# A change to a kernel

A Trainium2 kernel in raw Bass. Each change is traced through the code before it is run; then its result is given, and at the end why.

## The inputs

From the reference program:

~~~python
D_MODEL = 1024
BATCH = 1
SEQ = 1024
DEPTH = 2
CTX_LEN = 256
GRID_W = 64
NORM_EPS = 1e-6
N_MOD = 6
MIX_WIDTH = D_MODEL
SC_WIDTH = MIX_WIDTH // 2
SC_CONV = 3
SC_PAD_LEFT = 1
GLA_HEADS = 4
GLA_VALUE = MIX_WIDTH // 2
GLA_DV = GLA_VALUE // GLA_HEADS
GLA_DK = GLA_DV // 2
GLA_KEY = GLA_HEADS * GLA_DK
GLA_RANK = 16
GLA_TAU = 16.0
GLA_CHUNK = 64
EVEN_SIZES = (SC_WIDTH, SC_WIDTH, SC_WIDTH, GLA_KEY, GLA_VALUE)
EVEN_KV_SIZES = (GLA_KEY, GLA_VALUE, GLA_RANK, GLA_RANK)
EVEN_KV_START = 3 * SC_WIDTH + GLA_KEY + GLA_VALUE
EVEN_IN = EVEN_KV_START + GLA_KEY + GLA_VALUE + 2 * GLA_RANK
EVEN_OUT = SC_WIDTH + GLA_VALUE
LRU_WIDTH = MIX_WIDTH // 2
LRU_HEADS = 4
LRU_HEAD_DIM = LRU_WIDTH // LRU_HEADS
LRU_CONV = 4
LRU_PAD_LEFT = 2
LRU_C = 8.0
SG_WIDTH = MIX_WIDTH // 2
SG_GROUPS = 4
SG_GROUP_DIM = SG_WIDTH // SG_GROUPS
SG_CHUNK = 128
ODD_SIZES = (LRU_WIDTH, LRU_WIDTH, SG_WIDTH, SG_WIDTH)
ODD_IN = 2 * LRU_WIDTH + 2 * SG_WIDTH
N_EXPERTS = 16
~~~

The reference program's inputs, by name, type and shape:

~~~text
x: float32 [1, 1024, 1024]
c: float32 [1, 1024]
ctx: float32 [1, 256, 1024]
c_ctx: float32 [1024]
ada_w: float32 [2, 1024, 6144]
ada_b: float32 [2, 6144]
norm_mix_g: float32 [2, 1024]
norm_ffn_g: float32 [2, 1024]
norm_final_g: float32 [1024]
ev_w_in: float32 [1, 1024, 3104]
ev_conv_w: float32 [1, 3, 512]
ev_conv_b: float32 [1, 512]
ev_decay_up: float32 [1, 2, 16, 256]
ev_decay_b: float32 [1, 2, 256]
ev_norm_g: float32 [1, 512]
ev_w_out: float32 [1, 1024, 1024]
od_w_in: float32 [1, 1024, 2048]
od_conv_w: float32 [1, 4, 512]
od_conv_b: float32 [1, 512]
od_gate_a_w: float32 [1, 2, 4, 128, 128]
od_gate_a_b: float32 [1, 2, 512]
od_gate_x_w: float32 [1, 2, 4, 128, 128]
od_gate_x_b: float32 [1, 2, 512]
od_lambda: float32 [1, 2, 512]
od_sg_norm_g: float32 [1, 512]
od_sg_w: float32 [1, 4, 128, 128]
od_sg_b: float32 [1, 4, 128]
od_w_out: float32 [1, 1024, 1024]
moe_router: float32 [2, 1024, 16]
moe_w_gate: float32 [2, 16, 1024, 1024]
moe_w_up: float32 [2, 16, 1024, 1024]
moe_w_down: float32 [2, 16, 1024, 1024]
~~~

## The kernel

This version passes the check below. Parts that the changes do not touch are left out, as marked.

~~~python
from contextlib import ExitStack
import concourse.bass as bass
from concourse import mybir
F32 = mybir.dt.float32
F32R = mybir.dt.float32r
U32 = mybir.dt.uint32
ALU = mybir.AluOpType
ACT = mybir.ActivationFunctionType
AXX = mybir.AxisListType.X
P = 128
D = 1024
KC = D // P
# ... lines 13 to 15 left out
T = NT * P
LAT = TL * P
CTX = TC * P
BANK = 512
# ... lines 20 to 28 left out
NE = 16
CAPL = 2 * LAT // NE
CAPC = 2 * CTX // NE
# ... lines 32 to 44 left out
def build(nc, I, out):
    ctx = ExitStack()
    with ctx:
# ... lines 48 to 55 left out
        ident = sb("ident", P)
# ... lines 57 to 62 left out
        bc, bc_r = sb_twice("bc", 4 * D)
# ... lines 64 to 84 left out
        gcolT = sb("gcolT", 48)
# ... lines 86 to 89 left out
        R_C, R_Cr = sb_twice("R_C", KC * T)
# ... lines 91 to 119 left out
        XB = [R_W[:, 8192 + D * i:8192 + D * (i + 1)] for i in range(2)]
# ... lines 121 to 123 left out
        cathi = [R_Mr[:, 12288 + D * i:12288 + D * (i + 1)].rearrange("p (k t) -> p k t", k=KC) for i in range(2)]
        hN = [[region[:, a + D * i:a + D * (i + 1)].rearrange("p (k t) -> p k t", k=KC) for i in range(2)]
# ... lines 126 to 141 left out
        uS = [R_H[:, 8192:9216], R_H[:, 9216:10240], R_C[:, 8192:9216], R_C[:, 9216:10240]]
        affT = R_M[:, 14336:14336 + LAT // 2]
        raw = [R_M[:, UNIT * s:UNIT * (s + 1)] for s in range(7)] + [R_H[:, 0:UNIT]]
        wlo = [R_Hr[:, UNIT * s:UNIT * (s + 1)] for s in range(1, 5)]
        whi = [R_Wr[:, UNIT * s:UNIT * (s + 1)] for s in range(4)]
        xhi = [bc_r[:, D * i:D * (i + 1)].rearrange("p (k t) -> p k t", k=KC) for i in range(2)]
        hidh = R_Mr[:, 14336:15360].rearrange("p (k t) -> p k t", k=KC)
        xT = [R_C[:, 1280 * i:1280 * (i + 1)].rearrange("p (k c) -> p k c", k=KC) for i in range(2)]
        hidT = R_C[:, 2560:3840].rearrange("p (k c) -> p k c", k=KC)
        xlo = [R_Cr[:, 1280 * i:1280 * (i + 1)].rearrange("p (k c) -> p k c", k=KC) for i in range(2)]
        hidlo = R_Cr[:, 2560:3840].rearrange("p (k c) -> p k c", k=KC)
        xg = R_C[:, 3840:4864]
        xgc = R_C[:, 4864:5888]
        tmc = R_C[:, 5888:6400]
        silx = R_C[:, 6400:6912]
        hidc = R_C[:, 6912:7424]
        outc = R_C[:, 7424:8448]
        tkv = R_C[:, 9472:9600]
        tki = R_C[:, 9600:9728].bitcast(U32)
        tmo = R_C[:, 8448:9472]
        sil, hid, eout = XB[0], XB[1], XN
        FB = [R_M[:, D * t:D * (t + 1)] for t in range(TL)]
        ps = ctx.enter_context(nc.psum_tensor("ps", [P, 8, BANK], F32))
        def wide(s, n):
            return ps[:, 3 * s:3 * s + 3, :].rearrange("p b n -> p (b n)")[:, 0:n]
        xres = nc.dram_tensor("xres", [T, D], F32).ap()
        spill = nc.dram_tensor("spill", [P, KC * T], F32).ap()
        xnd = nc.dram_tensor("xnd", [T, D], F32).ap()
        gate_dram = nc.dram_tensor("gate_dram", [6, D], F32).ap()
# ... lines 171 to 295 left out
        raw_slot_loaded = [sem(f"raw_slot_loaded{i}") for i in range(8)]
        unit_high_done = sem("unit_high_done")
        unit_low_done = sem("unit_low_done")
        expert_unit_used = sem("expert_unit_used")
        context_matrix_done = sem("context_matrix_done")
# ... lines 301 to 314 left out
        context_gate_half_copied = sem("context_gate_half_copied")
        context_gate_summed = sem("context_gate_summed")
        context_silu_done = sem("context_silu_done")
        context_up_half_copied = sem("context_up_half_copied")
        context_up_summed = sem("context_up_summed")
        context_down_half_copied = sem("context_down_half_copied")
        context_down_summed = sem("context_down_summed")
        hidden_transposed = sem("hidden_transposed")
        hidden_low_done = sem("hidden_low_done")
        hidden_high_done = sem("hidden_high_done")
        expert_rows_done = sem("expert_rows_done")
        context_expert_rows_done = sem("context_expert_rows_done")
        rows_scattered = sem("rows_scattered")
        context_rows_scattered = sem("context_rows_scattered")
# ... lines 329 to 388 left out
        for i, (name, _, _) in enumerate(units):
# ... lines 390 to 397 left out
        def ada(pe, i):
# ... lines 399 to 401 left out
            if i < N_FIRST:
                w = ada_slot[i % 7]
                pe.wait_ge(raw_slot_loaded[i % 7], 16 * (i // 7 + 1))
# ... lines 405 to 433 left out
        def norm_transposes(pe, n, bank, last):
            pe.wait_ge(tile_normed, n + 1)
            if last is not None:
                pe.wait_ge(h_written_by_vector, last + 1)
                pe.wait_ge(h_written_by_scalar, last + 1)
# ... lines 439 to 448 left out
        def job(pe, j, u, beside=None):
# ... lines 450 to 454 left out
            for part, (c0, cn) in enumerate(SPLIT):
# ... lines 456 to 462 left out
                if part < 2 and beside is not None:
                    what, at = gap_ada(beside, part)
# ... lines 465 to 487 left out
        def v_tile(pe, x, t, s):
            vh, vl = pair_of(high_at, s), pair_of(raw_at, s)
            o = ps[:, 6 + x % 2, 0:256].rearrange("p (u n) -> p u n", u=2)
            for k in range(KC):
                xh, xl = tokens_of(R_Hr, k, t * P, P), tokens_of(R_Cr, k, t * P, P)
# ... lines 493 to 496 left out
        def pe_start(pe):
# ... lines 498 to 500 left out
            pe.transpose(ps[:, 7, P:P + 96], adab_row[0:96, :], ident[0:96, 0:96]).then_inc(vectors_transposed, 1)
# ... lines 502 to 628 left out
        def pe_wout(pe, l):
# ... lines 630 to 640 left out
            for i in range(nt + 3):
                if i < nt:
# ... lines 643 to 651 left out
                    for k in range(KC):
# ... lines 653 to 657 left out
                        for c in range(2):
                            o, cs = ps[:, 4 + 2 * (i % 2) + c, :], slice(c * BANK, (c + 1) * BANK)
                            xh, xl = cathi[i % 2][:, k, :], catlo[l][:, k, i * P:(i + 1) * P]
# ... lines 661 to 682 left out
                if i >= 3:
# ... lines 684 to 687 left out
                    pe.transpose(ps[0:NE, 3, 0:P], sm[:, 32 * (t % 2):32 * (t % 2) + NE], ident[:, :]).then_inc(affinities_transposed, 1)
# ... lines 689 to 691 left out
            pe.transpose(ps[:, 3, 0:ne], tkf[0:ne, :], ident[0:ne, 0:ne]).then_inc(ranked_transposed, 1)
# ... lines 693 to 702 left out
        def act_blocks(act, n, l, t, bank):
# ... lines 704 to 706 left out
            for k in range(KC // 2, KC):
                sc_, sh_ = columns(l, 1, k, t)
# ... lines 709 to 711 left out
        def dve_blocks(dve, n, l, t, bank):
# ... lines 713 to 715 left out
            for k in range(KC // 2):
                sc_, sh_ = columns(l, 1, k, t)
# ... lines 718 to 721 left out
        def act_normed_out(act, n, t, bank):
            act.wait_ge(normed_transposed, n + 1)
            nc.scalar.copy(tile_of(R_C, 4, t), ps[:, bank + 1, :].rearrange("p (k t) -> p k t", k=4)).then_inc(
                h_written_by_scalar, 1)
        def dve_normed_out(dve, n, t, bank):
            dve.wait_ge(normed_transposed, n + 1)
            nc.vector.tensor_copy(tile_of(R_C, 0, t), ps[:, bank, :].rearrange("p (k t) -> p k t", k=4)).then_inc(
                h_written_by_vector, 1)
        MODULATED = [(c0, cn, k) for c0, cn in SPLIT for k in range(KC)]
        def act_h_high(act, l, n0):
# ... lines 732 to 735 left out
            for c0, cn, k in MODULATED:
                sc_, sh_ = columns(l, 0, k, c0 // P)
                nc.scalar.activation(tokens_of(R_Hr, k, c0, cn), tokens_of(R_C, k, c0, cn), ACT.Identity,
                                     bias=sh_, scale=sc_).then_inc(h_high_done, 1)
        def dve_h_low(dve, own, l):
            done = len(MODULATED) * l
            last = None
            for i, (c0, cn, k) in enumerate(MODULATED):
                sc_, sh_ = columns(l, 0, k, c0 // P)
                x = tokens_of(R_C, k, c0, cn)
                dve.wait_ge(h_high_done, done + i + 1)
                full = own.mark(nc.vector.tensor_scalar(x, x, sc_, sh_, ALU.mult, ALU.add))
                if last is not None:
                    dve_h_rest(dve, *last)
                last = (full, c0, cn, k)
            dve_h_rest(dve, *last)
        def dve_h_rest(dve, full, c0, cn, k):
            dve.wait_ge(vector_own, full)
            nc.vector.tensor_tensor(tokens_of(R_Cr, k, c0, cn), tokens_of(R_C, k, c0, cn), tokens_of(R_Hr, k, c0, cn),
                                    ALU.subtract).then_inc(h_low_done, 1)
        def act_weight_high(act, u):
            act.wait_ge(unit_loaded[slot_of[u]], 16 * n_in_slot[u])
            nc.scalar.copy(whigh[slot_of[u]], wraw[slot_of[u]]).then_inc(weight_high_done, 1)
# ... lines 759 to 778 left out
        def dve_ada_columns(dve, a):
# ... lines 780 to 784 left out
            for w in range(2):
                src = columns_.rearrange("p (j q r) -> p r q j", j=4, q=4)[:, w]
# ... lines 787 to 823 left out
        def dve_decay_in(dve, pd):
            j = job_at[("dec", pd, False)]
            dve.wait_ge(job_done, j + 1)
            nc.vector.tensor_scalar(BX[:, pd, :], wide(j % 2, T), vcol[:, VEC["decay_b"] + pd:VEC["decay_b"] + pd + 1],
                                    None, ALU.add).then_inc(job_emptied_by_vector, 1)
# ... lines 829 to 1020 left out
        def load_gate_rows(sp, l):
            sp.wait_ge(gate_rows_stored, 64 if l == 0 else 96)
            for m, (l_, row, _, _) in enumerate(GATE_ROWS):
                if l_ == l:
                    sp.dma_start(bc[:, row * D:(row + 1) * D], gate_dram[m].partition_broadcast(P)).then_inc(gate_rows_loaded, 16)
# ... lines 1026 to 1029 left out
        def act_weights_high(act, l, c):
# ... lines 1031 to 1039 left out
            nc.scalar.copy(whi_out[:, 2 * c:2 * c + 2, :], wout[:, 2 * c:2 * c + 2, :]).then_inc(wout_high_done, 1)
# ... lines 1041 to 1066 left out
        def dve_wout(dve, own, l):
# ... lines 1068 to 1075 left out
            for i in range(nt + 3):
                if i + 1 < nt:
                    dve_tile_low(dve, l, i + 1)
                if i < nt:
# ... lines 1080 to 1085 left out
                    nc.vector.tensor_tensor(XB[n % 2], XB[n % 2], y, ALU.add).then_inc(residual_added, 1)
# ... lines 1087 to 1119 left out
            first, diff, v2, i2 = sm[:, 0:NE], sm[:, NE:2 * NE], sm[:, 2 * NE:3 * NE], sm[:, 3 * NE:4 * NE]
# ... lines 1121 to 1131 left out
        def act_wout(act, own, l):
# ... lines 1133 to 1140 left out
            for i in range(nt + 3):
# ... lines 1142 to 1145 left out
                if 2 <= i <= nt + 1:
# ... lines 1147 to 1149 left out
                    nc.scalar.copy(logit_parts[:, :], ps[:, 2, 0:P]).then_inc(logit_parts_copied, 1)
# ... lines 1151 to 1164 left out
        def sp_wout(sp, l):
# ... lines 1166 to 1185 left out
            sl, sc_ = (x_rows, c_rows) if l == 0 else (xres, xres)
            if l == 1:
                sp.wait_ge(spatial_gate_applied, TL + 4)
            for i in range(nt + 1):
                if i < nt:
# ... lines 1191 to 1196 left out
                    sp.dma_start(XB[n % 2], tok_tile(sl, sc_, i)).then_inc(tile_loaded[n % 2], 16)
# ... lines 1198 to 1221 left out
        def first_unit(l, m, e, odd):
            if isinstance(e, int) and e == 0 and m < 2:
                return 12 * NE * l + 4 * m, 4 * m
            if isinstance(e, int) and e == NE - 1 and m == 2:
                return 12 * NE * (l + 1) - 4, 4
            return 12 * NE * l + 12 * e + (-4, 0, 16)[m], (0 if odd else 4, 4 if odd else 0, 4 if odd else 0)[m]
        def loads_before(l, m, e2, odd):
            if isinstance(e2, int) and e2 == 0 and not odd and m < 2:
                return 24 * l
            if isinstance(e2, int) and e2 == NE // 2 - 1 and odd and m == 2:
                return 24 * l + 23
            return 24 * l + 3 * e2 + (((-1, 0, 2), (1, 1, 3))[odd][m])
        def matrix_order(e2, odd, l):
            e = 2 * e2 + odd
            steps = [] if isinstance(e, int) and e == NE else [(0, e, e2, odd), (1, e, e2, odd)]
            if not (isinstance(e, int) and e == 0):
                steps.append((2, e - 1, e2 if odd else e2 - 1, 1 - odd))
            return steps
        def moe_steps(eng, step):
            step(0, 0)
            step(0, 1)
            with eng.Fori(1, NE // 2 - 1) as e2:
                step(e2, 0)
                step(e2, 1)
            step(NE // 2 - 1, 0)
            step(NE // 2 - 1, 1)
        def units_done(l, m, e):
            return first_unit(l, m, e, 0)[0] + 4
        def matrix_number(m, e):
            if isinstance(e, int) and e == 0 and m < 2:
                return m
# ... lines 1253 to 1258 stand in the diff
        def sp_moe(sp, l):
            n0 = NE * l
            w = [I[x].rearrange("l e (j k p) n -> (l e j) p k n", j=4, p=P)
                 for x in ("moe_w_gate", "moe_w_up", "moe_w_down")]
            def load(m, e, e2, odd):
                u, slot = first_unit(l, m, e, odd)
                for j in range(4):
                    if isinstance(u, int) and u + j < 12 * NE * l + 6:
                        continue
# ... lines 1268 to 1278 stand in the diff
            if l == 1:
                sp.dma_start(bc[:, 3 * D:4 * D], I["norm_final_g"].partition_broadcast(P)).then_inc(odd_weights_loaded, 16)
            def step(e2, odd):
                for m in matrix_order(e2, odd, l):
                    load(*m)
            moe_steps(sp, step)
            load(2, NE - 1, NE // 2 - 1, 1)
        def pe_moe(pe, l):
            n0 = NE * l
            C = CAPC if l == 0 else 0
            def unit(m, e, e2, odd, j, lo, hi, bank):
                u, slot = first_unit(l, m, e, odd)
                pe.wait_ge(unit_high_done, u + j + 1)
                pe.wait_ge(unit_low_done, u + j + 1)
                wh, wl = (x[j].rearrange("p (k n) -> p k n", k=2) for x in (whi, wlo))
                for kk in range(2):
                    k = 2 * j + kk
                    for c in range(2):
                        o, cs = ps[:, bank + c, :], slice(c * BANK, (c + 1) * BANK)
                        pe.matmul(o, hi[:, k, :], wh[:, kk, cs], start=(k == 0), stop=False)
# ... lines 1299 to 1307 stand in the diff
                            q = 2 * kk + c
# ... lines 1309 to 1315 stand in the diff
                                       ident[:, :])
                if C:
# ... lines 1318 to 1347 stand in the diff
                        if not first:
# ... lines 1349 to 1372 stand in the diff
                                       ident[:, :])
                if C:
# ... lines 1375 to 1390 stand in the diff
            def high(m, e, e2, odd, j):
                u, slot = first_unit(l, m, e, odd)
                first_ada = (2, 1, 1, 1, 1, 1, 1, 0)[slot + j]
                act.wait_ge(raw_slot_loaded[slot + j], 16 * (loads_before(l, m, e2, odd) + 1 + first_ada))
                if not (isinstance(u, int) and u + j < 4):
                    act.wait_ge(expert_unit_used, u + j - 3)
                nc.scalar.copy(whi[j], raw[slot + j]).then_inc(unit_high_done, 1)
            def token_columns(n, par):
                x = xT[par]
                act.wait_ge(rows_transposed, n + 1)
                for k in range(KC // 2, KC):
                    sc_, sh_ = columns(l, 1, k, 0)
                    ins = nc.scalar.activation(x[:, k, 0:P], ps[:, 5, (k % 4) * P:(k % 4 + 1) * P], ACT.Identity,
                                               bias=sh_, scale=sc_)
                ins.then_inc(tokens_by_scalar, 1)
            def token_high(n, par):
# ... lines 1407 to 1419 stand in the diff
                n = n0 + e
                known = isinstance(e2, int)
                first, last = known and e == 0, known and e == NE - 1
                order_ = matrix_order(e2, odd, l)
# ... lines 1424 to 1429 stand in the diff
                if not last:
                    token_columns(n + 1, 1 - odd)
                high(*up, 2)
                act.wait_ge(expert_unit_used, units_done(l, 0, e))
                if not first:
                    act.wait_ge(hidden_done, n)
                nc.scalar.activation(sil, ps[:, 0:2, :].rearrange("p b n -> p (b n)"), ACT.Silu).then_inc(silu_done, 1)
                high(*up, 3)
                if C:
# ... lines 1439 to 1445 stand in the diff
                    act.wait_ge(context_gate_summed, n + 1)
                    nc.scalar.activation(silx[0:2 * C, :], silx[0:2 * C, :], ACT.Silu).then_inc(context_silu_done, 1)
                if not first:
                    for j in range(3):
# ... lines 1450 to 1464 stand in the diff
                act.wait_ge(tile_stored[0], 16 * (NT // 2))
            else:
                act.wait_ge(tile_stored[0], 16 * (NT // 2 + TL // 2))
            act.wait_ge(logits_done, NT if l == 0 else NT + TL)
            for j in range(3):
                high(0, 0, 0, 0, j)
            token_columns(n0, 0)
            token_high(n0, 0)
# ... lines 1473 to 1479 stand in the diff
            def low(m, e, e2, odd, j):
# ... lines 1481 to 1487 stand in the diff
                    sc_, sh_ = columns(l, 1, k, 0)
                    ins = nc.vector.tensor_scalar(x[:, k, 0:P], ps[:, 4, (k % 4) * P:(k % 4 + 1) * P], sc_, sh_,
# ... lines 1490 to 1496 stand in the diff
                dve.wait_ge(tokens_high_done, n + 1)
                x = xT[par][:, :, 0:P]
                nc.vector.tensor_tensor(xlo[par][:, :, 0:P], x, xhi[par], ALU.subtract).then_inc(tokens_low_done, 1)
            def result(e):
                n = n0 + e
                first = isinstance(e, int) and e == 0
                dve.wait_ge(expert_unit_used, units_done(l, 2, e))
                if not first:
                    dve.wait_ge(rows_scattered, n * 16)
# ... lines 1506 to 1523 stand in the diff
                known = isinstance(e2, int)
                first, last = known and e == 0, known and e == NE - 1
# ... lines 1526 to 1541 stand in the diff
                    for j in range(3):
                        low(*down, j)
                dve.wait_ge(expert_unit_used, units_done(l, 1, e))
                dve.wait_ge(silu_done, n + 1)
                if not first:
                    dve.wait_ge(hidden_transposed, n)
# ... lines 1548 to 1554 stand in the diff
                if not first:
                    low(*down, 3)
                for j in range(2 if last else 3):
# ... lines 1558 to 1571 stand in the diff
                dve.wait_ge(tile_stored[1], 16 * (NT // 2))
                dve.wait_ge(normed_stored, 16 * NT)
            else:
                dve.wait_ge(tile_stored[1], 16 * (NT // 2 + TL // 2))
# ... lines 1576 to 1587 stand in the diff
                at = spill[:, T * b:T * (b + 1)] if kind == "bg" else spill[:, T * (4 + b):T * (5 + b)]
                if kind == "bg":
                    pool.wait_ge(job_emptied_by_vector, emptied["dve"][j + 1])
                elif kind == "g":
                    pool.wait_ge(job_emptied_by_scalar, emptied["act"][j + 1])
                else:
                    continue
                pool.dma_start(at, TMP[2 + b % 2]).then_inc(spilled[b % 2], 16)
# ... lines 1596 to 1598 left out
            pool.dma_start(R_C[:, 4 * T:6 * T], spill[:, 4 * T:6 * T]).then_inc(features_reloaded, 16)
            pool.wait_ge(ada_unit_used, KC * (LATE[0] + 1))
            pool.wait_ge(features_reloaded, 16)
            pool.dma_start(R_C[:, 6 * T:8 * T], spill[:, 6 * T:8 * T]).then_inc(features_reloaded, 16)
            pool.wait_ge(features_reloaded, 32)
            pool.dma_start(R_C[:, 0:4 * T], spill[:, 0:4 * T]).then_inc(features_reloaded, 16)
        def pool_moe(pool, l):
            n0 = NE * l
            C = CAPC if l == 0 else 0
            def gather(count, first):
                n, e = count - 1, count - 1 - n0
                if not first:
                    pool.wait_ge(rows_gathered, n * 16)
                    pool.wait_ge(rows_transposed, n)
                pool.tensor_copy(gidx[:, 0:1], icolT[:, bass.ds(e, 1)]).then_inc(gather_index_set, 1)
                if C:
                    if not first:
                        pool.wait_ge(context_rows_gathered, n * 16)
                    pool.tensor_copy(gidx[0:C, 1:2], icolT[0:C, bass.ds(e + 32, 1)]).then_inc(context_gather_index_set, 1)
                pool.wait_ge(tokens_chosen, l + 1)
                pool.wait_ge(gather_index_set, count)
                pool.indirect_dma_start(out=xg, out_offset=None, in_=xnd,
                                        in_offset=bass.IndirectOffsetOnAxis(ap=gidx[:, 0:1], axis=0)).then_inc(rows_gathered, 16)
                if C:
                    pool.wait_ge(tokens_chosen, l + 1)
                    pool.wait_ge(context_gather_index_set, count)
                    pool.indirect_dma_start(out=xgc[0:C, :], out_offset=None, in_=xnd,
                                            in_offset=bass.IndirectOffsetOnAxis(ap=gidx[0:C, 1:2], axis=0)).then_inc(context_rows_gathered, 16)
            def scatter(count, first):
                n, e = count - 1, count - 1 - n0
                pool.wait_ge(expert_rows_done, count)
                if not first:
                    pool.wait_ge(rows_scattered, n * 16)
                    if C:
                        pool.wait_ge(context_rows_scattered, n * 16)
                pool.tensor_copy(gidx[:, 2:3], icolT[:, bass.ds(e, 1)]).then_inc(scatter_index_set, 1)
                if C:
                    pool.tensor_copy(gidx[0:C, 3:4], icolT[0:C, bass.ds(e + 32, 1)]).then_inc(context_scatter_index_set, 1)
                pool.wait_ge(tokens_chosen, l + 1)
                pool.wait_ge(scatter_index_set, count)
                pool.indirect_dma_start(out=xres, out_offset=bass.IndirectOffsetOnAxis(ap=gidx[:, 2:3], axis=0),
                                        in_=eout, in_offset=None, compute_op=ALU.add).then_inc(rows_scattered, 16)
                if C:
                    pool.wait_ge(tokens_chosen, l + 1)
                    pool.wait_ge(context_scatter_index_set, count)
                    pool.wait_ge(context_expert_rows_done, count)
                    pool.indirect_dma_start(out=xres, out_offset=bass.IndirectOffsetOnAxis(ap=gidx[0:C, 3:4], axis=0),
                                            in_=outc[0:C, :], in_offset=None, compute_op=ALU.add).then_inc(context_rows_scattered, 16)
# ... lines 1647 to 1661 left out
        def sp_final(sp):
            sp.wait_ge(rows_scattered, 16 * 2 * NE)
            sp.wait_ge(expert_rows_done, 2 * NE)
# ... lines 1665 to 1672 left out
        def act_final(act):
            n0 = norm0["final"]
            act.wait_ge(rows_scattered, 16 * 2 * NE)
            for t in range(TL):
# ... lines 1677 to 1680 left out
                nc.scalar.activation(st[:, q + 1:q + 2], st[:, q:q + 1], ACT.Sqrt, bias=epsc[:, 0:1],
                                     scale=1.0 / D).then_inc(root_taken, 1)
# ... lines 1683 to 1741 left out
        def act_odd(act, own):
# ... lines 1743 to 1755 left out
            nc.scalar.copy(sgwT.rearrange("p g n -> p (g n)"), ps[:, 7, :]).then_inc(spatial_weights_copied, 1)
# ... lines 1757 to 1759 left out
            for kind, b in odd_order:
# ... lines 1761 to 1777 left out
                if kind == "xb":
                    nc.scalar.copy(TMP[b], w).then_inc(job_emptied_by_scalar, 1)
# ... lines 1780 to 1805 left out
        def dve_odd(dve, own):
# ... lines 1807 to 1816 left out
            for kind, b in odd_order:
# ... lines 1818 to 1871 left out
                elif kind == "gx":
# ... lines 1873 to 1883 left out
                    if d == 0:
                        own.do(nc.vector.tensor_tensor_scan(h[:, LAT:T], TMP[0][:, LAT:T], TMP[1][:, LAT:T], 0.0,
                                                            ALU.mult, ALU.add))
                        nc.vector.tensor_tensor_scan(HL[:, c, :], TMP[0][:, 0:LAT], TMP[1][:, 0:LAT], h[:, T - 1:T],
                                                     ALU.mult, ALU.add).then_inc(lru_item_done, 1)
                    else:
# ... lines 1890 to 1895 left out
                        nc.vector.tensor_tensor(HL[:, c, :], HL[:, c, :], h[:, 0:LAT], ALU.add).then_inc(lru_item_done, 1)
# ... lines 1897 to 1909 left out
        def _(pool):
# ... lines 1911 to 1938 left out
        def _(sp):
# ... lines 1940 to 1949 left out
            for name, src, rows in small:
                sp.dma_start(vrow[VEC[name]:VEC[name] + rows, :],
                             flat(src).rearrange("(r n) -> r n", n=P)).then_inc(small_vectors_loaded, 16)
            sp.dma_start(adab_row[0:96, :], flat(I["ada_b"]).rearrange("(r n) -> r n", n=P)).then_inc(small_vectors_loaded, 16)
            for i in range(N_FIRST):
                if i >= 7:
                    sp.wait_ge(ada_unit_used, i - 6)
                sp.dma_start(ada_slot[i % 7], ada_source(i)).then_inc(raw_slot_loaded[i % 7], 16)
# ... lines 1958 to 1966 left out
            for i in range(len(even_late)):
                if index["cg0"] + i + 2 < n_even:
                    load_unit(index["cg0"] + i + 2)
                for part in range(2):
                    what, at = gap_ada(i, part)
# ... lines 1972 to 1986 left out
            sp.wait_ge(expert_unit_used, 12 * NE)
# ... lines 1988 to 1990 left out
            sp.wait_ge(context_rows_scattered, 16 * NE)
# ... lines 1992 to 2003 left out
        def _(pe):
# ... lines 2005 to 2013 left out
        def _(act):
# ... lines 2015 to 2061 left out
        def _(dve):
# ... lines 2063 to 2147 left out
~~~

## The check

Each version is built for the chip and then run in the instruction-level simulator with its race detector on. The run must end, and the outputs must be finite and agree with the reference within bounds. A version can fail by a data race, a semaphore race, a deadlock, NaN or inf, wrong values, a read of memory that it has not written, or a refusal by the build. The simulator fills memory that was never written with NaN and refuses most reads of bytes that still belong to an earlier tile. The race detector takes semaphore waits and drains, with what follows from them, as order. Queue order serves between TensorE's matmuls and transposes, except in the row-tile case below; on another engine it does not order a compute instruction's write after an earlier compute instruction's read, whatever the distance. It also counts as data races, when nothing orders them, two engines on one PSUM bank and 32-partition quadrant, reads included; two matmuls from different row tiles of one tiling mode into one bank and quadrant; and two Pool instructions in which different Q7 cores both read or both write the same 16 partitions, the cores being counted from each operand's start partition. A wait on an engine's compute instruction covers its earlier compute instructions. Most reads of SBUF or PSUM bytes last written under another tensor's name are refused, padding included.

## Change 1, to the kernel above

~~~diff
--- before.py
+++ after.py
@@ -1253,6 +1253,11 @@
             if isinstance(e, int) and e == NE - 1 and m == 2:
                 return 3 * NE - 1
             return 3 * e + (-1, 0, 4)[m]
+        def slot_loads(l, m, e, e2, odd, j):
+            at = first_unit(l, m, e, odd)[1] + j
+            return raw_slot_loaded[at], 16 * (loads_before(l, m, e2, odd) + 1 + (2, 1, 1, 1, 1, 1, 1, 0)[at])
+        def context_banks(e, odd):
+            return (7, 6, 7, 7, 6) if odd or isinstance(e, int) and e == 0 else (6, 7, 6, 6, 7)
         def load_first_unit(sp, l, u):
             w = (I["moe_w_gate"], I["moe_w_up"])[u // 4].rearrange("l e (j k p) n -> (l e j) p k n", j=4, p=P)
             sp.dma_start(raw[u].rearrange("p (k n) -> p k n", k=2), w[4 * NE * l + u % 4]).then_inc(raw_slot_loaded[u], 16)
@@ -1268,11 +1273,12 @@
                     if isinstance(u, int) and u + j == 12 * NE * l + 6:
                         sp.wait_ge(logits_done, NT if l == 0 else NT + TL)
                     if not (isinstance(u, int) and u < 12 * NE * l + 8):
-                        if l == 0:
-                            if j == 0:
-                                sp.wait_ge(context_matrix_done, matrix_number(m, e) - 1)
-                        else:
+                        if l == 1:
                             sp.wait_ge(unit_low_done, u + j - 7)
+                        elif odd == (m != 0):
+                            sp.wait_ge(expert_unit_used, u + j - 7)
+                        elif j == 0:
+                            sp.wait_ge(context_matrix_done, matrix_number(m, e) - 1)
                     src = w[m][(n0 + e) * 4 + j] if isinstance(e, int) else \
                         w[m][bass.ds((n0 + e) * 4 + j, 1)].rearrange("a p k n -> p (a k) n")
                     sp.dma_start(raw[slot + j].rearrange("p (k n) -> p k n", k=2), src).then_inc(raw_slot_loaded[slot + j], 16)
@@ -1299,9 +1305,11 @@
                         pe.matmul(o, hi[:, k, :], wl[:, kk, cs], start=False, stop=False)
                         ins = pe.matmul(o, lo[:, k, 0:P], wh[:, kk, cs], start=False, stop=(k == KC - 1))
                 ins.then_inc(expert_unit_used, 1)
-            def context_matrix(m, e, odd, full, cbank):
+            def context_matrix(m, e, e2, odd, full, cbank, ahead=False):
                 slot = first_unit(l, m, e, odd)[1]
                 for j in range(4):
+                    if ahead:
+                        pe.wait_ge(*slot_loads(l, m, e, e2, odd, j))
                     w = raw[slot + j].rearrange("p (k n) -> p k n", k=2)
                     for kk in range(2):
                         for c in range(2):
@@ -1309,7 +1317,7 @@
                             ins = pe.matmul(ps[32 * q:32 * q + C, cbank, :], full[:, 2 * j + kk, P:P + C],
                                             w[:, kk, c * BANK:(c + 1) * BANK], start=(j == 0), stop=(j == 3))
                 ins.then_inc(context_matrix_done, 1)
-            def token_columns(n):
+            def token_columns(n, bank):
                 pe.wait_ge(rows_gathered, (n + 1) * 16)
                 for k in range(KC):
                     ins = pe.transpose(ps[:, 4 + k // 4, (k % 4) * P:(k % 4 + 1) * P], xg[:, k * P:(k + 1) * P],
@@ -1318,30 +1326,23 @@
                     pe.wait_ge(constants_made, 1)
                     pe.wait_ge(context_rows_gathered, (n + 1) * 16)
                     for k in range(KC):
-                        ins = pe.transpose(ps[:, 7, k * C:(k + 1) * C], xgc[0:C, k * P:(k + 1) * P], ident[0:C, 0:C])
+                        ins = pe.transpose(ps[:, bank, k * C:(k + 1) * C], xgc[0:C, k * P:(k + 1) * P], ident[0:C, 0:C])
                 ins.then_inc(rows_transposed, 1)
-            def down(e, e2, odd, gate_read):
+            def down(e, e2, odd):
                 pe.wait_ge(hidden_low_done, n0 + e + 1)
                 for j in range(4):
                     unit(2, e, e2, odd, j, hidlo, hidh, 4)
-                if C:
-                    gate_read()
-                    context_matrix(2, e, odd, hidT, 6)
             def step(e2, odd):
                 e = 2 * e2 + odd
                 n = n0 + e
                 known = isinstance(e2, int)
                 first, second, last = known and e == 0, known and e == 1, known and e == NE - 1
                 x, xl, xh = xT[odd], xlo[odd], xhi[odd]
+                token_bank, gate_bank, up_bank, hidden_bank, down_bank = context_banks(e, odd)
+                before = matrix_order(e2, odd, l)[2][1:] if not first else None
                 pe.wait_ge(tokens_low_done, n + 1)
                 if not first:
                     pe.wait_ge(silu_done, n)
-                def down_read():
-                    if not first and not second:
-                        pe.wait_ge(context_down_half_copied, n - 1)
-                        pe.wait_ge(context_down_summed, n - 1)
-                def gate_read():
-                    pe.wait_ge(context_gate_summed, n + 1)
                 for j in range(4):
                     unit(0, e, e2, odd, j, xl, xh, 0)
                     if j == 2 and not last:
@@ -1349,24 +1350,33 @@
                             pe.wait_ge(hidden_low_done, n)
                             if not second:
                                 pe.wait_ge(expert_rows_done, n - 1)
-                        token_columns(n + 1)
-                if C:
-                    down_read()
-                    context_matrix(0, e, odd, x, 6)
+                                if C:
+                                    pe.wait_ge(context_down_half_copied, n - 1)
+                                    pe.wait_ge(context_down_summed, n - 1)
+                        token_columns(n + 1, token_bank)
+                if not first:
+                    pe.wait_ge(hidden_low_done, n)
+                if C and (odd or first):
+                    context_matrix(0, e, e2, odd, x, gate_bank)
                 if not last:
                     pe.wait_ge(tokens_by_vector, n + 2)
-                if not first:
-                    pe.wait_ge(hidden_low_done, n)
-                    if not second:
-                        pe.wait_ge(expert_rows_done, n - 1)
+                if not first and not second:
+                    pe.wait_ge(expert_rows_done, n - 1)
+                    if C and last:
+                        pe.wait_ge(context_down_half_copied, n - 1)
+                        pe.wait_ge(context_down_summed, n - 1)
+                if C and (odd or first):
+                    context_matrix(1, e, e2, odd, x, up_bank, ahead=True)
                 for j in range(4):
                     unit(1, e, e2, odd, j, xl, xh, 2)
-                if C:
-                    context_matrix(1, e, odd, x, 7)
+                if C and not (odd or first):
+                    context_matrix(1, e, e2, odd, x, up_bank)
+                    pe.wait_ge(context_gate_summed, n + 1)
+                    context_matrix(2, *before, hidT, down_bank, ahead=True)
                 if not first:
                     if not last:
                         pe.wait_ge(tokens_by_scalar, n + 2)
-                    down(*matrix_order(e2, odd, l)[2][1:], gate_read)
+                    down(*before)
                 pe.wait_ge(hidden_done, n + 1)
                 for k in range(KC):
                     ins = pe.transpose(ps[:, 2 + k // 4, (k % 4) * P:(k % 4 + 1) * P], hid[:, k * P:(k + 1) * P],
@@ -1375,16 +1385,23 @@
                     pe.wait_ge(constants_made, 1)
                     pe.wait_ge(context_hidden_done, n + 1)
                     for k in range(4):
-                        ins = pe.transpose(ps[:, 7, k * 2 * C:(k + 1) * 2 * C], hidc[0:2 * C, k * P:(k + 1) * P],
+                        ins = pe.transpose(ps[:, hidden_bank, k * 2 * C:(k + 1) * 2 * C], hidc[0:2 * C, k * P:(k + 1) * P],
                                            ident[0:2 * C, 0:2 * C])
                 ins.then_inc(hidden_transposed, 1)
-            token_columns(n0)
+                if C and odd:
+                    pe.wait_ge(context_gate_summed, n + 1)
+                    context_matrix(2, *before, hidT, down_bank)
+                    if not last:
+                        pe.wait_ge(hidden_low_done, n + 1)
+                        context_matrix(*matrix_order(e2 + 1, 0, l)[0], xT[0], context_banks(e + 1, 0)[1], ahead=True)
+            token_columns(n0, 7)
             moe_steps(pe, step)
+            pe.wait_ge(expert_rows_done, n0 + NE - 1)
+            down(NE - 1, NE // 2 - 1, 1)
             if C:
                 pe.wait_ge(context_down_half_copied, n0 + NE - 1)
                 pe.wait_ge(context_down_summed, n0 + NE - 1)
-            pe.wait_ge(expert_rows_done, n0 + NE - 1)
-            down(NE - 1, NE // 2 - 1, 1, lambda: None)
+                context_matrix(2, NE - 1, NE // 2 - 1, 1, hidT, 6)
         def act_moe(act, l):
             n0 = NE * l
             C = CAPC if l == 0 else 0
@@ -1407,13 +1424,13 @@
                 act.wait_ge(tokens_by_scalar, n + 1)
                 act.wait_ge(tokens_by_vector, n + 1)
                 nc.scalar.copy(xhi[par], xT[par][:, :, 0:P]).then_inc(tokens_high_done, 1)
-            def context_down(e):
+            def context_down(e, bank):
                 n = n0 + e
                 act.wait_ge(context_matrix_done, matrix_number(2, e) + 1)
                 if not (isinstance(n, int) and n == 0):
                     act.wait_ge(context_expert_rows_done, n)
                 for c in range(2):
-                    ins = nc.scalar.copy(tmo[0:C, c * BANK:(c + 1) * BANK], ps[64 + 32 * c:64 + 32 * c + C, 6, :])
+                    ins = nc.scalar.copy(tmo[0:C, c * BANK:(c + 1) * BANK], ps[64 + 32 * c:64 + 32 * c + C, bank, :])
                 ins.then_inc(context_down_half_copied, 1)
             def step(e2, odd):
                 e = 2 * e2 + odd
@@ -1424,6 +1441,7 @@
                 up, down = order_[1], order_[2] if not first else None
                 nxt = matrix_order(*((e2, 1) if odd == 0 else (e2 + 1, 0)), l)
                 following = nxt[0]
+                _, gate_bank, up_bank, _, down_bank = context_banks(e, odd)
                 high(*order_[0], 3)
                 high(*up, 0)
                 high(*up, 1)
@@ -1439,7 +1457,7 @@
                     act.wait_ge(context_matrix_done, matrix_number(0, e) + 1)
                     if not first:
                         act.wait_ge(context_hidden_done, n)
-                    nc.scalar.copy(tmc[0:2 * C, :], ps[64:128, 6, :]).then_inc(context_gate_half_copied, 1)
+                    nc.scalar.copy(tmc[0:2 * C, :], ps[64:128, gate_bank, :]).then_inc(context_gate_half_copied, 1)
                 if not last:
                     token_high(n + 1, 1 - odd)
                 if C:
@@ -1450,15 +1468,17 @@
                         high(*down, j)
                 if C:
                     act.wait_ge(context_matrix_done, matrix_number(1, e) + 1)
-                    nc.scalar.copy(tmc[0:2 * C, :], ps[64:128, 7, :]).then_inc(context_up_half_copied, 1)
+                    nc.scalar.copy(tmc[0:2 * C, :], ps[64:128, up_bank, :]).then_inc(context_up_half_copied, 1)
                 if not first:
                     high(*down, 3)
                 for j in range(2 if last else 3):
                     high(*following, j)
-                if C and not first:
-                    context_down(e - 1)
+                if C and not first and not odd:
+                    context_down(e - 1, down_bank)
                 act.wait_ge(hidden_transposed, n + 1)
                 nc.scalar.copy(hidh, ps[:, 2:4, :].rearrange("p b (k t) -> p (b k) t", k=4)).then_inc(hidden_high_done, 1)
+                if C and odd:
+                    context_down(e - 1, down_bank)
                 if last:
                     high(*following, 2)
             if l == 0:
@@ -1473,7 +1493,7 @@
             moe_steps(act, step)
             high(2, NE - 1, NE // 2 - 1, 1, 3)
             if C:
-                context_down(NE - 1)
+                context_down(NE - 1, 6)
         def dve_moe(dve, l):
             n0 = NE * l
             C = CAPC if l == 0 else 0
@@ -1481,7 +1501,7 @@
                 u, slot = first_unit(l, m, e, odd)
                 dve.wait_ge(unit_high_done, u + j + 1)
                 nc.vector.tensor_tensor(wlo[j], raw[slot + j], whi[j], ALU.subtract).then_inc(unit_low_done, 1)
-            def token_columns(n, par):
+            def token_columns(n, par, bank):
                 x = xT[par]
                 dve.wait_ge(rows_transposed, n + 1)
                 for k in range(KC // 2):
@@ -1490,7 +1510,7 @@
                                                   ALU.mult, ALU.add)
                 for k in range(KC if C else 0):
                     sc_, sh_ = columns(l, 1, k, TL)
-                    ins = nc.vector.tensor_scalar(x[:, k, P:P + C], ps[:, 7, k * C:(k + 1) * C], sc_, sh_,
+                    ins = nc.vector.tensor_scalar(x[:, k, P:P + C], ps[:, bank, k * C:(k + 1) * C], sc_, sh_,
                                                   ALU.mult, ALU.add)
                 ins.then_inc(tokens_by_vector, 1)
             def token_low(n, par):
@@ -1506,18 +1526,20 @@
                 nc.vector.scalar_tensor_tensor(out=eout, in0=ps[:, 4:6, :].rearrange("p b n -> p (b n)"),
                                                scalar=gcolT[:, bass.ds(e, 1)], in1=bc[:, 2 * D:3 * D],
                                                op0=ALU.mult, op1=ALU.mult).then_inc(expert_rows_done, 1)
-                if C:
-                    dve.wait_ge(context_down_half_copied, n + 1)
-                    for c in range(2):
-                        o = tmo[0:C, c * BANK:(c + 1) * BANK]
-                        ins = nc.vector.tensor_tensor(o, o, ps[32 * c:32 * c + C, 6, :], ALU.add)
-                    ins.then_inc(context_down_summed, 1)
-                    dve.wait_ge(context_down_summed, n + 1)
-                    if not first:
-                        dve.wait_ge(context_rows_scattered, n * 16)
-                    nc.vector.scalar_tensor_tensor(out=outc[0:C, :], in0=tmo[0:C, :],
-                                                   scalar=gcolT[0:C, bass.ds(e + 32, 1)], in1=bc[0:C, 3 * D:4 * D],
-                                                   op0=ALU.mult, op1=ALU.mult).then_inc(context_expert_rows_done, 1)
+            def context_result(e, bank):
+                n = n0 + e
+                first = isinstance(e, int) and e == 0
+                dve.wait_ge(context_down_half_copied, n + 1)
+                for c in range(2):
+                    o = tmo[0:C, c * BANK:(c + 1) * BANK]
+                    ins = nc.vector.tensor_tensor(o, o, ps[32 * c:32 * c + C, bank, :], ALU.add)
+                ins.then_inc(context_down_summed, 1)
+                dve.wait_ge(context_down_summed, n + 1)
+                if not first:
+                    dve.wait_ge(context_rows_scattered, n * 16)
+                nc.vector.scalar_tensor_tensor(out=outc[0:C, :], in0=tmo[0:C, :],
+                                               scalar=gcolT[0:C, bass.ds(e + 32, 1)], in1=bc[0:C, 3 * D:4 * D],
+                                               op0=ALU.mult, op1=ALU.mult).then_inc(context_expert_rows_done, 1)
             def step(e2, odd):
                 e = 2 * e2 + odd
                 n = n0 + e
@@ -1526,16 +1548,17 @@
                 order_ = matrix_order(e2, odd, l)
                 up, down = order_[1], order_[2] if not first else None
                 following = matrix_order(*((e2, 1) if odd == 0 else (e2 + 1, 0)), l)[0]
+                token_bank, gate_bank, up_bank, hidden_bank, down_bank = context_banks(e, odd)
                 low(*order_[0], 3)
                 low(*up, 0)
                 low(*up, 1)
                 if not last:
-                    token_columns(n + 1, 1 - odd)
+                    token_columns(n + 1, 1 - odd, token_bank)
                 low(*up, 2)
                 low(*up, 3)
                 if C:
                     dve.wait_ge(context_gate_half_copied, n + 1)
-                    nc.vector.tensor_tensor(silx[0:2 * C, :], tmc[0:2 * C, :], ps[0:2 * C, 6, :], ALU.add).then_inc(context_gate_summed, 1)
+                    nc.vector.tensor_tensor(silx[0:2 * C, :], tmc[0:2 * C, :], ps[0:2 * C, gate_bank, :], ALU.add).then_inc(context_gate_summed, 1)
                 if not last:
                     token_low(n + 1, 1 - odd)
                 if not first:
@@ -1548,7 +1571,7 @@
                 nc.vector.tensor_tensor(hid, sil, ps[:, 2:4, :].rearrange("p b n -> p (b n)"), ALU.mult).then_inc(hidden_done, 1)
                 if C:
                     dve.wait_ge(context_up_half_copied, n + 1)
-                    nc.vector.tensor_tensor(tmc[0:2 * C, :], tmc[0:2 * C, :], ps[0:2 * C, 7, :], ALU.add).then_inc(context_up_summed, 1)
+                    nc.vector.tensor_tensor(tmc[0:2 * C, :], tmc[0:2 * C, :], ps[0:2 * C, up_bank, :], ALU.add).then_inc(context_up_summed, 1)
                     dve.wait_ge(context_up_summed, n + 1)
                     dve.wait_ge(context_silu_done, n + 1)
                     nc.vector.tensor_tensor(hidc[0:2 * C, :], tmc[0:2 * C, :], silx[0:2 * C, :], ALU.mult).then_inc(context_hidden_done, 1)
@@ -1558,14 +1581,18 @@
                     low(*following, j)
                 if not first:
                     result(e - 1)
+                    if C and not odd:
+                        context_result(e - 1, down_bank)
                 dve.wait_ge(hidden_high_done, n + 1)
                 ins = nc.vector.tensor_tensor(hidlo[:, :, 0:P],
                                               ps[:, 2:4, :].rearrange("p b (k t) -> p (b k) t", k=4), hidh, ALU.subtract)
                 if C:
-                    src = ps[:, 7, 0:8 * C].rearrange("p (k h t) -> p h k t", k=4, h=2)
+                    src = ps[:, hidden_bank, 0:8 * C].rearrange("p (k h t) -> p h k t", k=4, h=2)
                     for h in range(2):
                         ins = nc.vector.tensor_copy(hidT[:, 4 * h:4 * h + 4, P:P + C], src[:, h])
                 ins.then_inc(hidden_low_done, 1)
+                if C and odd:
+                    context_result(e - 1, down_bank)
                 if last:
                     low(*following, 2)
             if l == 0:
@@ -1576,12 +1603,14 @@
                 dve.wait_ge(normed_stored, 16 * (NT + TL))
             low(0, 0, 0, 0, 0)
             low(0, 0, 0, 0, 1)
-            token_columns(n0, 0)
+            token_columns(n0, 0, 7)
             token_low(n0, 0)
             low(0, 0, 0, 0, 2)
             moe_steps(dve, step)
             low(2, NE - 1, NE // 2 - 1, 1, 3)
             result(NE - 1)
+            if C:
+                context_result(NE - 1, 6)
         def pool_spills(pool):
             for kind, b, _ in even_late:
                 j = job_at.get((kind, b, False))
~~~

### Trace

1. The hunks in order.
   - Helpers: `slot_loads` gives a semaphore and value; `context_banks` gives (token, gate, up, hidden, down) = (7,6,7,7,6) for odd or first, else (6,7,6,6,7).
   - SP: reload waits in layer 0.
   - PE: `context_matrix` gains `ahead`; token transposes take a bank; `down` loses its context part.
   - PE step: context gate, up and down are moved; there is a new tail after the hidden transposes, and a new epilogue.
   - ACT: banks become parameters; odd `context_down` moves after the `hidh` copy.
   - DVE: banks become parameters; `context_result` is split from `result`; for odd experts it runs after the `hidT` write.

2. Context matrix order, since `context_matrix_done` is a plain count.
   - e=0: gate0 gives 1, up0 gives 2.
   - e=1: gate1 3, up1 4, down0 5, gate2 ahead 6.
   - e=2: up2 7, down1 8.
   - e=3: gate3 9, up3 10, down2 11, gate4 12.
   - e=15: gate15 45, up15 46, down14 47; then down15 48 in the epilogue.
   - `3 * e + (-1, 0, 4)[m]` gives down0=4, gate2=5, up2=6, down1=7, down14=46, and the special case gives 47. The count and the numbering agree.

3. Does a slot get reloaded before the context matmuls have read it? Matrix k replaces matrix k-2.
   - The branch `odd == (m != 0)` covers gate even, up odd and down odd.
   - gate2 (units 20..23) replaces up1 (12..15) and waits for 13..16. Context up1 is issued `ahead` of those units, and a wait on a PE compute instruction covers its earlier ones.
   - down1 (28..31) replaces gate2, whose context part ran at the end of e=1, before its units.
   - up3 (36..39) replaces down1, whose context part precedes `down(*before)`.
   - down15 (188..191) waits 181..184 and replaces up15, also ahead.
   - The other branch: gate1 waits count 1, down0 waits 3 (gate1), up2 waits 5 (down0), gate3 waits 7 (up2). Each of those contexts follows its own units.
   - Every reload is ordered, the unit waits covering the high and low reads as well.

4. Do the `ahead` reads see loaded weights? For gate2, `matrix_order(1, 0, l)[0]` is (0, 2, 1, 0): slot 4, `loads_before` 2, so slot 4 is waited at 16*(2+1+1)=64. That is up0, up1, gate2 plus one ada load. For up0 in slot 7 the value is 16*(0+1+0)=16. The middle trip e2=6 asks for gate14 with loads_before 20, the value `high` uses too. The read is covered.

5. Banks. At e=1, tokens for 2 go to bank 7 after `hidden_low_done` 1, which covers expert 0's hidden read. Context up1 in bank 7 follows `tokens_by_vector` 3. down0 in bank 6 follows `context_gate_summed` 2. gate2 in bank 7 follows `hidden_low_done` 2. At e=2, tokens for 3 go to bank 6 after `context_down_summed` 1; up2 follows `tokens_by_vector` 4; down1 in bank 7 follows `context_gate_summed` 3; the hidden transposes in bank 6 follow `context_hidden_done` 3. At e=3, bank 7 waits `context_down_summed` 2. Bank reuse is ordered in these trips.

6. Operands of gate2 ahead: `xT[0][:, k, P:P+32]` is written by DVE before `tokens_by_vector` 3, which PE waits for during e=1. The next overwrite, for expert 4, follows `rows_transposed` 5, issued behind gate2 and up2 in the PE queue. That buffer closes.

7. What of `hidT`? It is one buffer, `R_C[:, 2560:3840]`, without parity. For even e=2, context down1 reads it after `hidden_low_done` 2 and before the hidden transposes of 2. DVE's rewrite needs `hidden_high_done` 3, hence `hidden_transposed` 3, which covers the earlier read. Even steps are ordered.

8. Odd e=1 (n=1). PE issues `ins.then_inc(hidden_transposed, 1)`, reaching 2, and only afterwards `context_matrix(2, *before, hidT, down_bank)`, with before = expert 0. Those matmuls read `hidT[:, 0..7, 128:160]`, holding expert 0's context hidden state. DVE in the same step does `wait_ge(hidden_high_done, 2)`, then `tensor_copy(hidT[:, 4 * h:4 * h + 4, P:P + C], src[:, h])` for expert 1, into the same bytes.

9. Does some other wait hold DVE back until the context down0 matmuls finish?
   - ACT raises `hidden_high_done` after `hidden_transposed` 2 only; its `context_down(e - 1)`, which waits `context_matrix_done` 5, now comes after that copy.
   - DVE's `result(0)` waits `expert_unit_used` 20, the main down0 units, which precede the transposes.
   - `context_result`, which would bring `context_down_half_copied`, is issued after the `hidT` copy when odd.
   - `low(*following, j)` touches gate2 units; their loads wait `expert_unit_used` 13..16 and their highs `expert_unit_used` up to 19. None needs count 5.
   - PE's `hidden_low_done` 2 wait comes after the down0 matmuls and orders gate2, not the reverse direction.
   Nothing orders PE's read of `hidT` against DVE's write. The removed form ran context down before the transposes, so `hidden_transposed` covered it. Here it does not. The Trainium skill's overview states that engines run in parallel and synchronize only through semaphores.

10. Could a deadlock stop the run first? PE at e=1 needs `context_gate_summed` 2, available early, and then `hidden_low_done` 2, which DVE reaches through `result(0)` and `hidden_high_done`. ACT's later `context_down(0)` needs count 5, already issued by PE. At e=2 PE's `context_down_summed` 1 follows from that. No cycle is seen, and the new matmul and copy operands have the same forms as the old ones.

11. Forecast: banks, slot reuse and counts hold. The unordered pair on `hidT` columns 128..159 appears at e=1 and again at every odd expert of layer 0, whatever the timing. Values could also go wrong if DVE overtakes PE, but the missing order is certain, so the race detector should report a data race first.

Verdict before the run: it fails with a data race (chance of passing: 4 in 100).

### Result

The version failed with a data race.

~~~text
RaceCondition: Single-core race (core 0)
WRITE(R_C) without proper synchronization with prior op READ(R_C) which is PE instruction #3864, but this WRITE is only synchronized with PE instructions through #3862.
Prior Instruction I-5666 :  PE Matmult out=[dt.float32@ps_set+134144:[[4096, 32], [1, 512]]] in=[dt.float32@R_M_set+512:[[15360, 128], [1, 512]], dt.float32@R_C_set+2688:[[10240, 128], [1, 32]]] start_tensor_calc=True stop_tensor_calc=False tile_size=(128, 32) tile_position=(0, 32) 
Current Instruction I-13592 : DVE TensorCopy out=[dt.float32@R_C_set+2688:[[10240, 128], [160, 4], [1, 32]]] in=[dt.float32@ps_set+3584:[[4096, 128], [64, 4], [1, 32]]] 
~~~

## Trying a fix

Steps 8 and 9 found this fault: the message's DVE TensorCopy writes `R_C_set+2688`, the context columns of `hidT`, unordered after PE instruction #3864; its waits reach only #3862. DVE must wait for the preceding context down; this keeps the moved matmuls in place.

~~~diff
--- before.py
+++ after.py
@@ -1588,4 +1588,6 @@
                                               ps[:, 2:4, :].rearrange("p b (k t) -> p (b k) t", k=4), hidh, ALU.subtract)
                 if C:
+                    if odd:
+                        dve.wait_ge(context_matrix_done, matrix_number(2, e - 1) + 1)
                     src = ps[:, hidden_bank, 0:8 * C].rearrange("p (k h t) -> p h k t", k=4, h=2)
                     for h in range(2):
~~~

At expert 1 the wait is for 5, at expert 15 for 47, exactly the preceding expert's context down, so its reads of `hidT` precede the copy. PE needs only `context_gate_summed` from the same step, which DVE raises earlier; gate2's later wait for `hidden_low_done` follows count 5, so no cycle appears. Even experts are ordered already. The remaining risk is a second race that the first report hid, since bank reuse and slot reloads were only traced. Chance of passing: 88 in 100.

The patched version passed the check.

The pass confirms that the wait orders the odd-step copy after the preceding context down and adds no deadlock; the patched version was not run on a chip. It cures the fault. DVE now holds the copy and `hidden_low_done` until those matmuls finish. "PE needs only `context_gate_summed` from the same step" is false: the transposes before it wait for `hidden_done` and `context_hidden_done`, also raised earlier. Waiting for `context_down_half_copied` would serve too.

## Why change 1 failed

A semaphore raised on a PE compute instruction covers that instruction and the compute instructions before it, never a later one; the check's statement on waits gives this rule. Before the change each context down preceded the transposes, so `hidden_transposed`, passed on through `hidden_high_done`, protected `hidT`.

A chip could compute wrong values too: the Trainium skill's big-picture page calls unsynchronised concurrent access a real hazard, so the down product could use the wrong expert's values (not run).

The trace in hindsight. Steps 8 and 9 decided it: they name the exact matmul and copy, and test each wait that might have held DVE back. Recounted against the code, the matrix numbers (down0 4, gate2 5, down15 47), the reload waits 13..16 and 181..184, the load value 64 and units 188..191 all hold.

The patched version adds one DVE wait and leaves the matrix order, the banks and the reload waits as they were. Its pass therefore settles in simulation the doubts of steps 3 to 6 and, with the new wait in place, the deadlock question of step 10.

The claim that every odd expert of layer 0 repeats the race follows from the code; the message shows one pair. Step 4 leaned on left-out lines: its count of the loads in slot 4 takes up0's load from calls of `load_first_unit`, and the ada load from `N_FIRST`, neither of which is printed. The values agree with the `first_ada` tuple.

To carry over. When a consumer's read is moved behind the semaphore increment that used to cover it, look for the next writer of its operand and check that this writer is still ordered after the read, for example by a wait for an increment on the read itself or on something ordered after it. A second half of the buffer only moves that need to the next write of the same half.
